# A change to a kernel

A Trainium2 kernel in Tile for eight cores. Each change is traced through the code before it is run; then its result is given, and at the end why.

## The inputs

From the reference program:

~~~python
D_MODEL = 1024
BATCH = 1
SEQ = 512
DEPTH = 2
CHUNK = 64
Q_BLOCK = 128
N_MIXERS = 2
N_RET_LAYERS = (DEPTH + 1) // 2
N_DIFF_LAYERS = DEPTH // 2
MIX_WIDTH = D_MODEL
MEM_LEN = 256
MEM_HEADS = 4
MEM_HEAD_DIM = 64
MEM_WIDTH = MEM_HEADS * MEM_HEAD_DIM
MAIN_WIDTH = MIX_WIDTH - MEM_WIDTH
RET_HEADS = 6
RET_V_DIM = MAIN_WIDTH // RET_HEADS
RET_QK_DIM = RET_V_DIM // 2
DIFF_HEADS = 6
DIFF_HEAD_DIM = MAIN_WIDTH // (2 * DIFF_HEADS)
DIFF_V_DIM = 2 * DIFF_HEAD_DIM
IN_WIDTH = 3 * MAIN_WIDTH + MEM_WIDTH
FFN_DIM = -(-8 * D_MODEL // (3 * 256)) * 256
EPS = 1e-6
kernel_name = 'hybrid_retention_diffattn_block'
_drawn_inputs = setup_float32
def setup_float32(seed: int = 0) -> dict:
    key = jax.random.key(0)
    ks = jax.random.split(key, 24)
    n = jax.random.normal
    f = jnp.float32
    def gain(k, shape):
        return 1.0 + 0.02 * n(k, shape, f)
    return {
        'x': n(ks[0], (BATCH, SEQ, D_MODEL), f),
        'mem': n(ks[1], (BATCH, MEM_LEN, D_MODEL), f),
        'attn_norm_w': gain(ks[2], (DEPTH, D_MODEL)),
        'w_in': n(ks[3], (DEPTH, D_MODEL, IN_WIDTH), f) * D_MODEL ** -0.5,
        'w_out': n(ks[4], (DEPTH, MIX_WIDTH, D_MODEL), f) * MIX_WIDTH ** -0.5,
        'mem_norm_w': gain(ks[5], (D_MODEL,)),
        'w_mem_kv': n(ks[6], (DEPTH, D_MODEL, 2 * MEM_WIDTH), f) * D_MODEL ** -0.5,
        'mem_q_norm_w': gain(ks[7], (DEPTH, MEM_HEAD_DIM)),
        'mem_k_norm_w': gain(ks[8], (DEPTH, MEM_HEAD_DIM)),
        'ret_gn_w': gain(ks[9], (N_RET_LAYERS, RET_HEADS, RET_V_DIM)),
        'diff_q_norm_w': gain(ks[10], (N_DIFF_LAYERS, DIFF_HEAD_DIM)),
        'diff_k_norm_w': gain(ks[11], (N_DIFF_LAYERS, DIFF_HEAD_DIM)),
        'diff_lambda_q1': 0.1 * n(ks[12], (N_DIFF_LAYERS, DIFF_HEAD_DIM), f),
        'diff_lambda_k1': 0.1 * n(ks[13], (N_DIFF_LAYERS, DIFF_HEAD_DIM), f),
        'diff_lambda_q2': 0.1 * n(ks[14], (N_DIFF_LAYERS, DIFF_HEAD_DIM), f),
        'diff_lambda_k2': 0.1 * n(ks[15], (N_DIFF_LAYERS, DIFF_HEAD_DIM), f),
        'diff_subln_w': gain(ks[16], (N_DIFF_LAYERS, DIFF_V_DIM)),
        'ffn_norm_w': gain(ks[17], (DEPTH, D_MODEL)),
        'w_gate_up': n(ks[18], (DEPTH, D_MODEL, 2 * FFN_DIM), f) * D_MODEL ** -0.5,
        'w_down': n(ks[19], (DEPTH, FFN_DIM, D_MODEL), f) * FFN_DIM ** -0.5,
    }
def setup_float32(seed=0):
    import zlib
    import numpy as np
    out = dict(_drawn_inputs(seed))
    spreads = {}
    factors = {'mem_norm_w': 8.0,
     'mem_q_norm_w': 8.0,
     'mem_k_norm_w': 8.0,
     'ret_gn_w': 4.634,
     'diff_q_norm_w': 5.833,
     'diff_k_norm_w': 6.27,
     'diff_lambda_q2': 200.0,
     'diff_subln_w': 109.597,
     'ffn_norm_w': 2.803,
     'diff_lambda_q1': 2.959}
    for name, (base, spread) in spreads.items():
        noise = np.random.default_rng([zlib.crc32(name.encode()), seed]).standard_normal(out[name].shape)
        drawn = base * np.exp(spread * noise) if base else spread * noise
        out[name] = __import__('jax').numpy.asarray(drawn.astype(out[name].dtype))
    for name, factor in factors.items():
        out[name] = (out[name] * factor).astype(out[name].dtype)
    return out
def setup_inputs():
    return {k: jnp.asarray(v).astype(jnp.bfloat16) for k, v in setup_float32(0).items()}
~~~

## The kernel

This version passes the check below. Parts that the changes do not touch are left out, as marked.

~~~python
import math
import numpy as np
import concourse.bass as bass
import concourse.tile as tile
from concourse import mybir
AF = mybir.ActivationFunctionType
OP = mybir.AluOpType
AX = mybir.AxisListType
BF = mybir.dt.bfloat16
FH = mybir.dt.float16
F32 = mybir.dt.float32
ALL = [list(range(8))]
EPS = 1e-6
LAMBDA_INIT = 0.8 - 0.6 * math.exp(-0.3 * 1)
# ... lines 15 to 21 stand in the diff
def _tables():
    a = np.arange(128)[:, None].astype(np.float64)
    b = np.arange(512)[None, :].astype(np.float64)
    dec = np.zeros((8, 128, 512), np.float32)
    bias = np.zeros((8, 128, 512), np.float32)
    for c in range(8):
        h = c % 6
        lg = math.log(1.0 - 2.0 ** (-5.0 - h))
        d = np.exp(lg * np.abs(b - a)) * 64 ** -0.5
        dec[c] = np.where(b // 64 >= a // 64, d, 0.0)
        slope = 2.0 ** (-8.0 * (h + 1) / 6)
        j = b - 384
        bias[c] = np.where(np.floor(j / 64) <= a // 64, -slope * np.abs(a - j), -1e30)
    return dec.astype(np.float16), bias
def kernel(tc, ins, outs):
    nc = tc.nc
    out = outs[0]
    pid = nc.partition_id()
    head = pid % 6
    dec_np, bias_np = _tables()
    dec_d = nc.inline_tensor(dec_np, name="dec_table")
    bias_d = nc.inline_tensor(bias_np, name="bias_table")
    V, S, G, T = nc.vector, nc.scalar, nc.gpsimd, nc.tensor
    NLE = "natural_log_exp_and_others"
    with (
        tc.sbuf_pool(name="wp", bufs=1) as wp,
        tc.sbuf_pool(name="cp", bufs=1) as cp,
        tc.sbuf_pool(name="sp", bufs=2) as sp,
        tc.tile_pool(name="dp", bufs=1, space=bass.MemoryType.DRAM) as dp,
        tc.psum_pool(name="pp", bufs=8) as pp,
    ):
        def ps(dt=F32):
            return pp.tile([128, 512], dt, name="ps", tag="ps")
        def after(inst, prev, sync=False):
# ... lines 56 to 63 stand in the diff
                after(pre, region["pre"])
            region["pre"], region["insts"] = pre, []
        def lut(*a, **k):
            i = S.activation(*a, **k)
# ... lines 68 to 88 stand in the diff
        w_qk0 = wp.tile([128, 8, 128], BF, name="w_qk0")
        w_g0 = wp.tile([128, 8, 128], BF, name="w_g0")
        w_v = [wp.tile([128, 8, 128], BF, name=f"w_v{l}") for l in range(2)]
        w_q1 = wp.tile([128, 8, 128], BF, name="w_q1")
        w_k1 = wp.tile([128, 8, 128], BF, name="w_k1")
        w_qc = [wp.tile([128, 8, 256], BF, name=f"w_qc{l}") for l in range(2)]
        w_mk = [wp.tile([128, 8, 256], BF, name=f"w_mk{l}") for l in range(2)]
        w_mv = [wp.tile([128, 8, 256], BF, name=f"w_mv{l}") for l in range(2)]
        w_o = [wp.tile([128, 8, 1024], BF, name=f"w_o{l}", tag=f"w_o{l}") for l in range(2)]
        w_gt = [wp.tile([128, 8, FF], BF, name=f"w_gt{l}") for l in range(2)]
        w_up = [wp.tile([128, 8, FF], BF, name=f"w_up{l}") for l in range(2)]
        w_dn = [wp.tile([128, 3, 1024], BF, name=f"w_dn{l}") for l in range(2)]
        dec = cp.tile([128, 512], FH, name="dec")
        bias = cp.tile([128, 512], F32, name="bias")
        gate_ev = []
        def dma(dst, src):
            d = nc.sync.dma_start(out=dst, in_=src)
            for g in gate_ev:
                after(d, g, sync=True)
        def load(dst, src, n=1):
# ... lines 109 to 132 stand in the diff
            dma(w_dn[l][0:96, 2, :], ins["w_down"][l, 256:352, :])
        def loads_3():
            load(w_up[0][:], wview("w_gate_up", 0, pid * FF + 2816, FF), 2)
            load_dn(0)
        def loads_4():
            load(w_mk[1][:], wview("w_mem_kv", 1, 0, 256))
            load(w_mv[1][:], wview("w_mem_kv", 1, 256, 256))
            for i, nm in enumerate(["diff_lambda_q1", "diff_lambda_q2", "diff_lambda_k1", "diff_lambda_k2"]):
                dma(lamr[:, i, :], ins[nm][:, :])
            load(w_k1[:], wview("w_in", 1, pid * 128 + 768, 128))
            load(w_q1[:], wview("w_in", 1, pid * 128, 128))
            load(w_v[1][:], wview("w_in", 1, pid * 128 + 1536, 128))
            load(w_qc[1][:], wview("w_in", 1, 2304, 256))
            dma(bias[:], bias_d[bass.ds(pid, 1), :, :].rearrange("a p f -> p (a f)"))
        def loads_5():
            load(w_o[1][:, 0:4], wview("w_out", 1, 0, 1024)[:, 0:4], 2)
        def loads_6():
            load(w_o[1][:, 4:8], wview("w_out", 1, 0, 1024)[:, 4:8], 2)
            load(w_gt[1][:], wview("w_gate_up", 1, pid * FF, FF), 2)
            load(w_up[1][:], wview("w_gate_up", 1, pid * FF + 2816, FF), 2)
            load_dn(1)
        ident_f = cp.tile([128, 128], F32, name="ident_f")
        V.tensor_copy(ident_f[:], ident[:])
        ones = cp.tile([128, 128], BF, name="ones")
        V.memset(ones[:], 1.0)
        bones = cp.tile([128, 128], BF, name="bones")
# ... lines 159 to 162 left out
        V.tensor_copy(bones_f[:], bones[:])
        ones_f = cp.tile([1, 128], F32, name="ones_f")
        V.memset(ones_f[:], 1.0)
        eps = cp.tile([128, 1], F32, name="eps")
        V.memset(eps[:], EPS)
        kz = cp.tile([128, 512], FH, name="kz")
        G.memset(kz[64:128, :], 0.0)
        qbd = cp.tile([128, 2, 128], F32, name="qbd")
        G.memset(qbd[:], 0.0)
        cols = cp.tile([128, 40], F32, name="cols")
        p_c = ps()
        T.matmul(p_c[:, 0:40], vecs[:], ident[0:40, 0:40], start=True, stop=True)
        V.tensor_copy(cols[:], p_c[:, 0:40])
        c2 = cp.tile([128, 8], F32, name="c2")
        def small_cols():
            V.tensor_copy(vec2[0:6, 64:128], vec2[0:6, 0:64])
            p_c2 = ps()
            T.matmul(p_c2[:, 0:8], vec2[0:8, :], ident[0:8, 0:8], start=True, stop=True)
            V.tensor_copy(c2[:], p_c2[:, 0:8])
# ... lines 182 to 188 stand in the diff
            lsum = cp.tile([1, 2], F32, name="lsum")
            V.tensor_reduce(lsum[:], lprod[:], AX.X, OP.add)
            lut(lsum[:], lsum[:], AF.Exp)
            lam1 = cp.tile([1, 1], F32, name="lam1")
            V.tensor_tensor(lam1[:], lsum[:, 1:2], lsum[:, 0:1], OP.subtract)
# ... lines 194 to 200 stand in the diff
        def norm_T(px, n, wcol, want_lo, nm, h=None, hl=None):
            p3 = px.rearrange("p (a b) -> p a b", a=8)
            sq = sp.tile([128, 8, n], BF, name="sq" + nm, tag="sq")
            S.activation(sq[:], p3, AF.Square)
            xw = sp.tile([128, 8, n], F32, name="xw" + nm, tag="xw", bufs=1)
            V.tensor_tensor(xw[:], p3, wcol.unsqueeze(2).broadcast_to([128, 8, n]), OP.mult)
            p = ps()
            for k in range(8):
                T.matmul(p[:, 0:n], ones[:], sq[:, k, :], start=k == 0, stop=k == 7)
            rs = sp.tile([128, n], F32, name="rso" + nm, tag="rso")
            rstd_of(rs[:], p[:, 0:n], 1024)
            h = h or sp.tile([128, 8, n], FH, name="h" + nm, tag="hown")
            rb = rs[:, :].unsqueeze(1).broadcast_to([128, 4, n])
            for g in (0, 4):
                V.tensor_tensor(h[:, g:g + 4, :], xw[:, g:g + 4, :], rb, OP.mult)
            if not want_lo:
                return h, None
            hl = hl or sp.tile([128, 8, n], FH, name="hl" + nm, tag="hlo", bufs=1)
# ... lines 219 to 222 left out
        def exchange(pairs, stream=None, **kw):
            with tc.collective(replica_groups=ALL, shared_outs=[d for d, _ in pairs], sems=len(pairs), stream=stream) as cc:
                incs = []
                for sem, (d, s) in zip(cc.sems, pairs):
                    incs.append(cc.remote_dma_broadcast_einops(d, s, remote_sem=sem, **kw))
                for sem, inc, (d, s) in zip(cc.sems, incs, pairs):
                    cc.wait_inc(sem, inc, acquire=[d])
                gate_ev[:] = [cc.triggers[0]]
        def gather_h(h):
            hh = [sp.tile([128, 8, 4, 64], FH, name=f"hT{g}", tag=f"hT{g}", bufs=1) for g in range(2)]
            exchange([(hh[g][:], h[:, 4 * g:4 * g + 4, :]) for g in range(2)], repeat="R p k f -> S p R k f")
            return lambda k: hh[k // 4][:, :, k % 4, :]
# ... lines 235 to 238 left out
        def mem_norm():
            p = ps()
            for k in range(8):
                T.matmul(p[:, k * 32:(k + 1) * 32], mem_own[:, k * 128:(k + 1) * 128], ident[0:32, 0:32], start=True, stop=True)
            norm_T(p[:, 0:256], 32, cols[:, 32:40], True, "m", memh, meml)
        def mem_k(l):
            pk = ps()
            for hp in range(2):
                for k in range(8):
                    for i, m in enumerate((memh, meml)):
                        T.matmul(pk[:, hp * 32:(hp + 1) * 32], w_mk[l][:, k, hp * 128:(hp + 1) * 128], m[:, k, :],
                                 start=k == 0 and i == 0, stop=k == 7 and i == 1)
            sq = sp.tile([128, 64], F32, name="sqm", tag="sqm", bufs=1)
            S.activation(sq[:], pk[:, 0:64], AF.Square)
            p2 = ps()
            T.matmul(p2[:, 0:64], bones_f[:], sq[:], start=True, stop=True)
            rs = sp.tile([128, 64], F32, name="rsm", tag="rsm", bufs=1)
            rstd_of(rs[:], p2[:, 0:64], 64)
            ks = sp.tile([128, 64], F32, name="ks", tag="ks", bufs=1)
            V.scalar_tensor_tensor(ks[:], pk[:, 0:64], c2[:, 4 + l:5 + l], rs[:], OP.mult, OP.mult)
            return ks
        def mem_v(l):
            pv = ps()
            for k in range(8):
                T.matmul(pv[0:32, 0:256], memh[:, k, :], w_mv[l][:, k, :], start=k == 0, stop=k == 7)
            vs = sp.tile([32, 256], FH, name="vs", tag="vs", bufs=1)
            V.tensor_copy(vs[:], pv[0:32, 0:256])
            return vs
        def mem_share(l, ks, vs):
            vd = dp.tile([256, 256], FH, name=f"vd{l}")
            with tc.collective(replica_groups=ALL, shared_outs=[mk[l][:], vd[:]], sems=2, stream="mem") as cc:
                i0 = cc.remote_dma_broadcast_einops(mk[l][:], ks[:].rearrange("p (a f) -> p a f", a=2), remote_sem=cc.sems[0], repeat="R p a f -> S p R a f")
                i1 = cc.remote_dma_broadcast_einops(vd[:], vs[:], remote_sem=cc.sems[1], repeat="R p f -> S (R p) f")
                cc.wait_inc(cc.sems[0], i0, acquire=[mk[l][:]])
                cc.wait_inc(cc.sems[1], i1, acquire=[vd[:]])
                gate_ev[:] = [cc.triggers[0]]
            nc.scalar.dma_start(out=mv[l][:], in_=vd[:].rearrange("(t p) f -> p t f", p=128))
        def mem_q(l, h, hl):
            pq = ps()
            for hp in range(2):
                for k in range(8):
                    for i, m in enumerate((h, hl)):
                        T.matmul(pq[:, hp * 64:(hp + 1) * 64], w_qc[l][:, k, hp * 128:(hp + 1) * 128], m[:, k, :],
                                 start=k == 0 and i == 0, stop=k == 7 and i == 1)
            sq = sp.tile([128, 128], F32, name="sqq", tag="sqq", bufs=1)
            S.activation(sq[:], pq[:, 0:128], AF.Square)
            p2 = ps()
            T.matmul(p2[:, 0:128], bones_f[:], sq[:], start=True, stop=True)
            rs = sp.tile([128, 128], F32, name="rsq", tag="rsq", bufs=1)
            rstd_of(rs[:], p2[:, 0:128], 64)
            for hh in range(2):
                a, b = hh * 64, hh * 64 + 64
                V.scalar_tensor_tensor(qbd[a:b, :, a:b], pq[a:b, 0:128].rearrange("p (a b) -> p a b", a=2),
                                       c2[a:b, 2 + l:3 + l], rs[a:b, :].rearrange("p (a b) -> p a b", a=2), OP.mult, OP.mult)
        def mem_scores(l):
            p_s = ps()
            for hp in range(2):
                T.matmul(p_s[:, hp * 256:(hp + 1) * 256], qbd[:, hp, :], mk[l][:, :, hp, :], start=True, stop=True)
            nm = sp.tile([128, 2], F32, name="nm", tag="nmm")
            V.tensor_reduce(nm[:], p_s[:].rearrange("p (a b) -> p a b", a=2), AX.X, OP.max, negate=True)
            P = sp.tile([128, 2, 256], FH, name="Pm", tag="Pm", bufs=1)
            sm = sp.tile([128, 2], F32, name="sm", tag="smm")
            for hp in range(2):
                lut(P[:, hp, :], p_s[:, hp * 256:(hp + 1) * 256], AF.Exp, bias=nm[:, hp:hp + 1], accum_out=sm[:, hp:hp + 1])
            return P, sm
        def mem_out(l, P, sm):
            V.reciprocal(sm[:], sm[:])
            dg = sp.tile([128, 2, 128], FH, name="dgm", tag="dgm")
# ... lines 307 to 309 left out
            for hp in range(2):
                for jt in range(2):
                    i = hp * 2 + jt
                    T.matmul(p_t[:, i * 128:(i + 1) * 128], P[:, hp, jt * 128:(jt + 1) * 128], dg[:, hp, :], start=True, stop=True)
            PT = sp.tile([128, 512], FH, name="PTm", tag="PTm", bufs=1)
            S.copy(PT[:], p_t[:])
            p_o = ps()
            for hp in range(2):
                for jt in range(2):
                    i = hp * 2 + jt
                    T.matmul(p_o[:, hp * 128:(hp + 1) * 128], mv[l][:, jt, hp * 128:(hp + 1) * 128], PT[:, i * 128:(i + 1) * 128],
                             start=jt == 0, stop=jt == 1)
            om = sp.tile([128, 2, 64], FH, name="om", tag="om")
            for hh in range(2):
                a, b = hh * 64, hh * 64 + 64
                V.tensor_copy(om[a:b, :, :], p_o[a:b, 0:256].rearrange("p (a b) -> p a b", a=2)[:, :, a:b])
            return om
        def project(ws, hr, order):
            pw = [ps() for _ in ws]
            for i, g in order:
# ... lines 330 to 407 stand in the diff
                for c in range(2):
# ... lines 409 to 463 stand in the diff
            pu = [None] * 3
            def mms(p, w, m, g):
                n = min(128, FF - m * 128)
                for k in range(4 * g, 4 * g + 4):
                    T.matmul(p[0:n, :], w[:, k, m * 128:m * 128 + n], hr(k), start=k == 0, stop=k == 7)
            def gate(m):
                n = min(128, FF - m * 128)
                sl = sp.tile([128, 512], FH, name="sl", tag="sg")
                lut(sl[0:n, :], pg[m][0:n, :], AF.Silu)
                return sl
            def mult(m, sl):
                n = min(128, FF - m * 128)
                V.tensor_tensor(act[0:n, m, :], pu[m][0:n, :], sl[0:n, :], OP.mult)
            pg[0], pu[0], pg[1], pu[1] = ps(), ps(), ps(), ps()
            mms(pg[0], w_gt[l], 0, 0)
            mms(pu[0], w_up[l], 0, 0)
            mms(pg[1], w_gt[l], 1, 0)
            mms(pg[0], w_gt[l], 0, 1)
            sl = gate(0)
            mms(pu[0], w_up[l], 0, 1)
            mult(0, sl)
            mms(pg[1], w_gt[l], 1, 1)
            sl = gate(1)
            mms(pu[1], w_up[l], 1, 0)
            mms(pu[1], w_up[l], 1, 1)
            mult(1, sl)
            pg[2], pu[2] = ps(), ps()
            for g in range(2):
                mms(pg[2], w_gt[l], 2, g)
            sl = gate(2)
# ... lines 494 to 506 stand in the diff
                            T.matmul(pd[i][:], w_dn[l][0:n, m, ct * 128:(ct + 1) * 128], act[0:n, m, :], start=m == 0, stop=m == 2)
                        if 2 in ms:
                            src = pd[i][:].rearrange("p (r c) -> p r c", r=8)
                            if i % 2 == 0:
                                V.tensor_copy(snd[g][:, :, i, :], src)
                            else:
                                S.copy(snd[g][:, :, i, :], src)
            exchange([(rcv[g][:], snd[g][:].rearrange("p r c f -> p r (c f)")) for g in range(2)], rearrange="R p S f -> S p R f")
            if l == 0:
                loads_5()
            for g in range(2):
# ... lines 518 to 553 stand in the diff
            if l == 0:
# ... lines 555 to 561 stand in the diff
        for g in range(2):
            V.tensor_copy(xf[:, g * 4:(g + 1) * 4, :].rearrange("p a b -> p (a b)"), p_x[:, g * 256:(g + 1) * 256])
            p = ps()
            for i in range(4):
                T.transpose(p[0:64, i * 128:(i + 1) * 128], xf[:, g * 4 + i, :], ident_f[:])
            V.tensor_copy(ob[:, g * 4:(g + 1) * 4, :].rearrange("p a b -> p (a b)"), p[0:64, :])
        exchange([(oall[:, g], ob[:, g * 4:(g + 1) * 4, :].rearrange("p a b -> p (a b)")) for g in range(2)], repeat="R p f -> S p R f")
        for g in range(2):
            (nc.sync if g == 0 else nc.scalar).dma_start(
                out=out[0][:, g * 512:(g + 1) * 512].rearrange("(r p) d -> p r d", p=64), in_=oall[:, g])
~~~

## The check

Each version is built for the chip and then run in the instruction-level simulator with its race detector on. The run must end, and the outputs must be finite and agree with the reference within bounds. A version can fail by a data race, a semaphore race, a deadlock, NaN or inf, wrong values, a read of memory that it has not written, or a refusal by the build. The simulator fills memory that was never written with NaN and refuses most reads of bytes that still belong to an earlier tile. Tile gives a tile its slot at its first write; tiles of one tag take their slots in the order in which the code first writes them, while other ready work may be reordered; a deadlock over slots is found when the kernel is built. The race detector takes semaphore waits and drains, with what follows from them, as order. Queue order serves between TensorE's matmuls and transposes, except in the row-tile case below; on another engine it does not order a compute instruction's write after an earlier compute instruction's read, whatever the distance. It also counts as data races, when nothing orders them, two engines on one PSUM bank and 32-partition quadrant, reads included; two matmuls from different row tiles of one tiling mode into one bank and quadrant; and two Pool instructions in which different Q7 cores both read or both write the same 16 partitions, the cores being counted from each operand's start partition. A wait on an engine's compute instruction covers its earlier compute instructions. Most reads of SBUF or PSUM bytes last written under another tensor's name are refused, padding included.

## Change 1, to the kernel above

~~~diff
--- before.py
+++ after.py
@@ -15,7 +15,6 @@
 FF = 352
 def input_shard_spec():
     return {
-        "x": (None, ("core_a", "core_b", "hbm"), None),
         "mem": (None, ("core_a", "core_b", "hbm"), None),
         "w_down": (None, ("core_a", "core_b", "hbm"), None),
     }
@@ -56,8 +55,8 @@
             cls = mybir.DependencyClass.Sync if sync else mybir.DependencyClass.NoSync
             tc.add_manual_dep(inst.ins, prev.ins.name, mybir.DependencyInfo(cls, mybir.DependencyReason.DATA), reason="order")
         region = {"pre": None, "insts": []}
-        def table(silu):
-            pre = S.preload_act_table(AF.Silu) if silu else S.preload_act_table_set(NLE)
+        def table(name):
+            pre = S.preload_act_table(AF.Silu) if name == "silu" else S.preload_act_table_set(name)
             for i in region["insts"]:
                 after(pre, i)
             if region["pre"] is not None:
@@ -68,21 +67,26 @@
             after(i, region["pre"])
             region["insts"].append(i)
             return i
-        table(False)
+        table(NLE)
         ident = cp.tile([128, 128], FH, name="ident")
         G.memset(ident[:], 1.0)
         G.affine_select(out=ident[:], in_=ident[:], pattern=[[-1, 128]], compare_op=OP.is_equal,
                         fill=0.0, base=0, channel_multiplier=1)
-        x_own = cp.tile([64, 1024], BF, name="x_own")
+        ident_b = cp.tile([128, 128], BF, name="ident_b")
+        V.tensor_copy(ident_b[:], ident[:])
+        x_own = sp.tile([64, 1024], BF, name="x_own", tag="act", bufs=1)
+        xf = [sp.tile([128, 2, 1024], BF, name=f"xf{i}", tag=f"rcv{i}", bufs=1) for i in range(2)]
+        xT = [sp.tile([128, 4, 512], FH, name=f"xTf{g}", tag=f"hT{g}", bufs=1) for g in range(2)]
         mem_own = cp.tile([32, 1024], BF, name="mem_own")
         vecs = cp.tile([40, 128], BF, name="vecs")
         vec2 = cp.tile([32, 128], BF, name="vec2")
         V.memset(vec2[:], 0.0)
         lamr = cp.tile([1, 4, 64], BF, name="lamr")
-        nc.sync.dma_start(out=x_own[:], in_=ins["x"][0])
         nc.scalar.dma_start(out=vecs[0:16, :], in_=ins["attn_norm_w"][:, :].flatten().rearrange("(a b) -> a b", b=128))
         nc.scalar.dma_start(out=vecs[16:32, :], in_=ins["ffn_norm_w"][:, :].flatten().rearrange("(a b) -> a b", b=128))
         nc.scalar.dma_start(out=vecs[32:40, :], in_=ins["mem_norm_w"][:].rearrange("(a b) -> a b", b=128))
+        for t in range(4):
+            nc.sync.dma_start(out=xf[t // 2][:, t % 2, :], in_=ins["x"][0, t * 128:(t + 1) * 128, :])
         nc.sync.dma_start(out=mem_own[:], in_=ins["mem"][0])
         def wview(name, l, c0, n):
             return ins[name][l, :, bass.ds(c0, n)].rearrange("(k p) c -> p k c", p=128)
@@ -109,24 +113,24 @@
             k = dst.shape[1] // n
             for i in range(n):
                 dma(dst[:, i * k:(i + 1) * k], src[:, i * k:(i + 1) * k])
-        load(w_mk[0][:], wview("w_mem_kv", 0, 0, 256))
-        load(w_g0[:], wview("w_in", 0, pid * 128 + 1536, 128))
         load(w_qk0[:, :, 0:64], wview("w_in", 0, pid * 64, 64))
         load(w_qk0[:, :, 64:128], wview("w_in", 0, pid * 64 + 384, 64))
-        def loads_1():
-            dma(vec2[2:4, 0:64], ins["mem_q_norm_w"][:, :])
-            dma(vec2[4:6, 0:64], ins["mem_k_norm_w"][:, :])
-            dma(vec2[0:1, 0:64], ins["diff_q_norm_w"][:, :])
-            dma(vec2[1:2, 0:64], ins["diff_k_norm_w"][:, :])
-            dma(vec2[6:7, :], ins["ret_gn_w"][0, bass.ds(head, 1), :])
-            dma(vec2[7:8, :], ins["diff_subln_w"][:, :])
-            load(w_v[0][:], wview("w_in", 0, pid * 128 + 768, 128))
-            load(w_qc[0][:], wview("w_in", 0, 2304, 256))
-            load(w_mv[0][:], wview("w_mem_kv", 0, 256, 256))
-            dma(dec[:], dec_d[bass.ds(pid, 1), :, :].rearrange("a p f -> p (a f)"))
-            load(w_o[0][:, 0:4], wview("w_out", 0, 0, 1024)[:, 0:4], 2)
+        dma(dec[:], dec_d[bass.ds(pid, 1), :, :].rearrange("a p f -> p (a f)"))
+        load(w_v[0][:], wview("w_in", 0, pid * 128 + 768, 128))
+        nc.scalar.dma_start(out=vec2[2:4, 0:64], in_=ins["mem_q_norm_w"][:, :])
+        nc.scalar.dma_start(out=vec2[4:6, 0:64], in_=ins["mem_k_norm_w"][:, :])
+        nc.scalar.dma_start(out=vec2[0:1, 0:64], in_=ins["diff_q_norm_w"][:, :])
+        nc.scalar.dma_start(out=vec2[1:2, 0:64], in_=ins["diff_k_norm_w"][:, :])
+        nc.scalar.dma_start(out=vec2[7:8, :], in_=ins["diff_subln_w"][:, :])
+        dma(vec2[6:7, :], ins["ret_gn_w"][0, bass.ds(head, 1), :])
+        dma(x_own[:], ins["x"][0, bass.ds(pid * 64, 64), :])
+        load(w_mk[0][:], wview("w_mem_kv", 0, 0, 256))
+        load(w_mv[0][:], wview("w_mem_kv", 0, 256, 256))
+        load(w_qc[0][:], wview("w_in", 0, 2304, 256))
+        load(w_g0[:], wview("w_in", 0, pid * 128 + 1536, 128))
         def loads_2():
-            load(w_o[0][:, 4:8], wview("w_out", 0, 0, 1024)[:, 4:8], 2)
+            load(w_o[0][:], wview("w_out", 0, 0, 1024), 4)
+        def loads_2b():
             load(w_gt[0][:], wview("w_gate_up", 0, pid * FF, FF), 2)
         def load_dn(l):
             dma(w_dn[l][:, 0:2, :], ins["w_down"][l, 0:256, :].rearrange("(k p) c -> p k c", p=128))
@@ -182,7 +186,9 @@
             V.tensor_scalar(c2[:, 7:8], c2[:, 7:8], 1.0 - LAMBDA_INIT, None, OP.mult)
             V.tensor_scalar(c2[:, 0:1], c2[:, 0:1], 0.125, None, OP.mult)
             V.tensor_scalar(c2[:, 2:4], c2[:, 2:4], 0.125, None, OP.mult)
-        neglam = cp.tile([128, 1], F32, name="neglam")
+            V.tensor_scalar(c2[:, 6:7], c2[:, 6:7], 0.5, None, OP.mult)
+        onelam = cp.tile([128, 2], F32, name="onelam")
+        V.memset(onelam[:, 0:1], 1.0)
         def make_lambda():
             lprod = cp.tile([1, 2, 64], F32, name="lprod")
             V.tensor_tensor(lprod[:], lamr[:, 0:2, :], lamr[:, 2:4, :], OP.mult)
@@ -194,7 +200,7 @@
             V.tensor_scalar(lam1[:], lam1[:], -LAMBDA_INIT, None, OP.add)
             p_l = ps()
             T.matmul(p_l[:, 0:1], ones_f[:], lam1[:], start=True, stop=True)
-            V.tensor_copy(neglam[:], p_l[:, 0:1])
+            V.tensor_copy(onelam[:, 1:2], p_l[:, 0:1])
         def rstd_of(dst, ss, n):
             lut(dst, ss, AF.Ln, bias=eps[0:dst.shape[0], :], scale=1.0 / n)
             lut(dst, dst, AF.Exp, scale=-0.5)
@@ -330,78 +336,142 @@
                 for k in range(4 * g, 4 * g + 4):
                     T.matmul(pw[i][:], ws[i][:, k, :], hr(k), start=k == 0, stop=k == 7)
             return pw
-        def flip_v(p):
-            vT = sp.tile([128, 512], FH, name="vT", tag="vT", bufs=1)
-            S.copy(vT[:], p[:])
-            p2 = ps(FH)
-            for t in range(4):
-                T.transpose(p2[:, t * 128:(t + 1) * 128], vT[:, t * 128:(t + 1) * 128], ident[:])
-            v = sp.tile([128, 512], FH, name="v", tag="v", bufs=1)
-            V.tensor_copy(v[:], p2[:])
-            return v
-        def head_norm(po, wcol, gate, dst, n=256):
+        def head_rs(po, n=256, tail=()):
             sq = sp.tile([128, n], BF, name="sqh", tag="sqh")
             S.activation(sq[:], po, AF.Square)
             p2 = ps()
-            T.matmul(p2[:, 0:n], ones[:], sq[:], start=True, stop=True)
+            T.matmul(p2[:, 0:n], ones[:], sq[:], start=True, stop=not tail, skip_group_check=bool(tail))
+            for i, e in enumerate(tail):
+                T.matmul(p2[:, i * 128:(i + 1) * 128], e.broadcast_to([128, 128]), ident_f[:], start=False,
+                         stop=i == len(tail) - 1, skip_group_check=True)
             rs = sp.tile([128, n], F32, name="rsh", tag="rsh")
-            rstd_of(rs[:], p2[:, 0:n], 128)
-            if gate is None:
-                V.scalar_tensor_tensor(dst, po, wcol, rs[:], OP.mult, OP.mult)
+            if tail:
+                lut(rs[:], p2[:, 0:n], AF.Ln, scale=1.0 / 128)
+                lut(rs[:], rs[:], AF.Exp, scale=-0.5)
             else:
-                o1 = sp.tile([128, n], FH, name="o1", tag="o1")
-                V.scalar_tensor_tensor(o1[:], po, wcol, rs[:], OP.mult, OP.mult)
-                V.tensor_tensor(dst, o1[:], gate, OP.mult)
-        def retention(hr, send, mem_h):
-            ks = mem_k(0)
-            pg, pqk, pv = project([w_g0, w_qk0, w_v[0]], hr, [(0, 0), (1, 0), (0, 1), (1, 1), (2, 0), (2, 1)])
-            sg = sp.tile([128, 512], FH, name="sg", tag="sg")
-            lut(sg[:], pg[:], AF.Silu)
-            table(False)
-            vs = mem_v(0)
-            mem_share(0, ks, vs)
-            loads_2()
+                rstd_of(rs[:], p2[:, 0:n], 128)
+            return rs
+        def head_norm(po, wcol, dst):
+            rs = head_rs(po)
+            V.scalar_tensor_tensor(dst, po, wcol, rs[:], OP.mult, OP.mult)
+        def embed():
+            ss = cp.tile([128, 4], F32, name="ss")
+            junk = sp.tile([128, 1024], BF, name="junk", tag="sq")
+            for t in range(4):
+                src = xf[t // 2][:, t % 2, :]
+                p = pp.tile([128, 8, 128], BF, name="psx", tag="ps")
+                for k in range(8):
+                    T.transpose(p[:, k, :], src[:, k * 128:(k + 1) * 128], ident_b[:])
+                ts = slice(t * 128, (t + 1) * 128)
+                V.tensor_tensor(xT[0][:, :, ts], p[:, 0:4, :], cols[:, 0:4].unsqueeze(2).broadcast_to([128, 4, 128]), OP.mult)
+                V.tensor_tensor(xT[1][:, 0:2, ts], p[:, 4:6, :], cols[:, 4:6].unsqueeze(2).broadcast_to([128, 2, 128]), OP.mult)
+                for k in (6, 7):
+                    S.activation(xT[1][:, k - 4, ts], p[:, k, :], AF.Copy, scale=cols[:, k:k + 1])
+                S.activation(junk[:], src, AF.Square, accum_out=ss[:, t:t + 1])
+            rs4 = cp.tile([128, 4], F32, name="rs4")
+            rs2 = cp.tile([128, 4], F32, name="rs2")
+            e4 = cp.tile([128, 4], F32, name="e4")
+            lut(rs4[:], ss[:], AF.Ln, bias=eps[:], scale=1.0 / 1024)
+            lut(rs2[:], rs4[:], AF.Exp, scale=-1.0)
+            lut(rs4[:], rs4[:], AF.Exp, scale=-0.5)
+            G.tensor_scalar(e4[:], ss[:], 128 * EPS / 1024, 128 * EPS * EPS, OP.mult, OP.add)
+            return rs4, rs2, e4
+        def retention(send):
+            hr = lambda k: xT[k // 4][:, k % 4, :]
+            rs4, rs2, e4 = embed()
+            (pqk,) = project([w_qk0], hr, [(0, 0), (0, 1)])
+            mem_norm()
             qk = sp.tile([128, 512], FH, name="qk", tag="qk", bufs=1)
             V.tensor_copy(qk[:], pqk[:])
             S.copy(kz[0:64, :], pqk[64:128, :])
-            v = flip_v(pv)
+            pv = ps()
+            for t in range(4):
+                for k in range(8):
+                    T.matmul(pv[:, t * 128:(t + 1) * 128], hr(k)[:, t * 128:(t + 1) * 128], w_v[0][:, k, :], start=k == 0, stop=k == 7)
+            v = sp.tile([128, 512], FH, name="v", tag="v", bufs=1)
+            S.copy(v[:], pv[:])
             pss = []
             for t in range(4):
                 n = 512 - 128 * t
                 p_s = ps()
                 T.matmul(p_s[:, 0:n], kz[:, t * 128:(t + 1) * 128], qk[:, t * 128:512], start=True, stop=True)
                 pss.append(p_s)
-            po = ps()
+            small_cols()
+            ks = mem_k(0)
+            sTs = []
             for t in range(4):
                 n = 512 - 128 * t
                 sT = sp.tile([128, 512], FH, name="sT", tag="sT")
-                V.tensor_tensor(sT[:, 0:n], pss[t][:, 0:n], dec[:, 0:n], OP.mult)
+                V.scalar_tensor_tensor(sT[:, 0:n], pss[t][:, 0:n], rs2[:, t:t + 1], dec[:, 0:n], OP.mult, OP.mult)
+                sTs.append(sT)
+                if t == 0:
+                    po = ps()
                 T.matmul(po[:, t * 128:512], v[:, t * 128:(t + 1) * 128], sT[:, 0:n], start=t == 0, stop=t == 3)
-            mem_q(0, *mem_h)
+            vs = mem_v(0)
+            mem_share(0, ks, vs)
+            loads_2()
+            rsh = [head_rs(po[:, g * 256:(g + 1) * 256], tail=[e4[:, 2 * g + i:2 * g + i + 1] for i in range(2)]) for g in range(2)]
+            p_x = ps()
+            for k in range(8):
+                T.matmul(p_x[:, k * 64:(k + 1) * 64], x_own[:, k * 128:(k + 1) * 128], ident[0:64, 0:64], start=True, stop=True)
+            x0 = sp.tile([128, 512], F32, name="x0", tag="xT")
+            S.copy(x0[:], p_x[:])
+            h, hl = norm_T(p_x[:], 64, cols[:, 0:8], True, "a")
+            mem_q(0, h, hl)
+            p_r = ps()
+            for t in range(4):
+                T.matmul(p_r[:, t * 128:(t + 1) * 128], rs4[:, t:t + 1].broadcast_to([128, 128]), ident_f[:], start=True, stop=True)
+            rsb = sp.tile([128, 512], F32, name="rsb", tag="rs5")
+            S.copy(rsb[:], p_r[:])
+            (pg,) = project([w_g0], hr, [(0, 0), (0, 1)])
+            z = sp.tile([128, 512], F32, name="z", tag="sc", bufs=3)
+            V.tensor_tensor(z[:], pg[:], rsb[:], OP.mult)
+            table("exp_and_others")
+            th = sp.tile([128, 512], F32, name="th", tag="sc", bufs=3)
+            lut(th[:], z[:], AF.Tanh, scale=0.5)
+            o1 = sp.tile([128, 512], FH, name="o1", tag="sg")
             for g in range(2):
                 c = slice(g * 256, g * 256 + 256)
-                head_norm(po[:, c], c2[:, 6:7], sg[:, c], send[:, c])
-            return mem_out(0, *mem_scores(0))
-        def block_norm(p, wcol, dsts):
-            sq = sp.tile([128, 512], BF, name="sqb", tag="sq")
-            S.activation(sq[:], p[:], AF.Square)
-            p2 = ps()
-            T.matmul(p2[:], bones[:], sq[:], start=True, stop=True)
-            rs = sp.tile([128, 512], F32, name="rsb", tag="rs5")
-            rstd_of(rs[:], p2[:], 64)
-            for a, b, d in dsts:
-                V.scalar_tensor_tensor(d[a:b, :], p[a:b, :], wcol[a:b, :], rs[a:b, :], OP.mult, OP.mult)
+                V.scalar_tensor_tensor(o1[:, c], po[:, c], c2[:, 6:7], rsh[g][:], OP.mult, OP.mult)
+            V.scalar_tensor_tensor(z[:], th[:], 1.0, z[:], OP.add, OP.mult)
+            V.tensor_tensor(send[:], o1[:], z[:], OP.mult)
+            mP = mem_scores(0)
+            table(NLE)
+            return x0, mem_out(0, *mP)
         def diffattn(hr, send, mem_h):
             mem_q(1, *mem_h)
-            pk, pq, pv = project([w_k1, w_q1, w_v[1]], hr, [(0, 0), (1, 0), (0, 1), (1, 1), (2, 0), (2, 1)])
+            pk, pq = ps(), ps()
+            def proj(p, w, g):
+                for k in range(4 * g, 4 * g + 4):
+                    T.matmul(p[:], w[:, k, :], hr(k), start=k == 0, stop=k == 7)
+            def bsum(p):
+                sq = sp.tile([128, 512], BF, name="sqb", tag="sq")
+                S.activation(sq[:], p[:], AF.Square)
+                return sq
+            def brs(sq):
+                p2 = ps()
+                T.matmul(p2[:], bones[:], sq[:], start=True, stop=True)
+                rs = sp.tile([128, 512], F32, name="rsb", tag="rs5")
+                rstd_of(rs[:], p2[:], 64)
+                return rs
+            proj(pk, w_k1, 0)
+            proj(pq, w_q1, 0)
+            proj(pk, w_k1, 1)
+            sqk = bsum(pk)
+            proj(pq, w_q1, 1)
+            sqq = bsum(pq)
+            rk = brs(sqk)
+            pv = ps()
+            proj(pv, w_v[1], 0)
+            rq = brs(sqq)
+            proj(pv, w_v[1], 1)
             kT = sp.tile([128, 512], FH, name="kT", tag="qk", bufs=1)
-            block_norm(pk, c2[:, 1:2], [(0, 128, kT)])
+            V.scalar_tensor_tensor(kT[:], pk[:], c2[:, 1:2], rk[:], OP.mult, OP.mult)
+            vT = sp.tile([128, 512], FH, name="vT", tag="vT", bufs=1)
+            S.copy(vT[:], pv[:])
             qn = sp.tile([128, 512], FH, name="qn", tag="qn", bufs=1)
-            block_norm(pq, c2[:, 0:1], [(0, 128, qn)])
-            v = flip_v(pv)
-            mP = mem_scores(1)
-            make_lambda()
-            order = (3, 2, 1, 0)
+            for c in (slice(256, 512), slice(0, 256)):
+                V.scalar_tensor_tensor(qn[:, c], pq[:, c], c2[:, 0:1], rq[:, c], OP.mult, OP.mult)
             scs = {}
             def scores(t):
                 n = 128 * (t + 1)
@@ -409,55 +479,69 @@
                     p = ps()
                     T.matmul(p[:, 0:n], qn[64 * c:64 * c + 64, t * 128:(t + 1) * 128], kT[64 * c:64 * c + 64, 0:n], start=True, stop=True)
                     scs[t, c] = p
+            nm = sp.tile([128, 8], F32, name="nmd", tag="nm", bufs=1)
+            sm = sp.tile([128, 8], F32, name="smd", tag="sm", bufs=1)
+            Ps = {}
             def soft(t):
                 n = 128 * (t + 1)
-                nm = sp.tile([128, 2], F32, name="nmd", tag="nm")
-                sm = sp.tile([128, 2], F32, name="smd", tag="sm")
-                P = sp.tile([128, 2, 512], FH, name="Pd", tag="Pd")
+                P = sp.tile([128, 2, 512], FH, name="Pd", tag="Pd", bufs=3)
                 for c in range(2):
+                    i = 2 * t + c
                     sc = sp.tile([128, 512], F32, name="sc", tag="sc", bufs=3)
-                    V.tensor_tensor_reduce(sc[:, 0:n], scs[t, c][:, 0:n], bias[:, 512 - n:512], -1.0, 3.0e38, OP.add, OP.min, nm[:, c:c + 1])
-                    lut(P[:, c, 0:n], sc[:, 0:n], AF.Exp, bias=nm[:, c:c + 1], scale=-1.0, accum_out=sm[:, c:c + 1])
-                return P, sm
-            def diag(sm):
-                V.reciprocal(sm[:], sm[:])
-                V.tensor_tensor(sm[:, 1:2], sm[:, 1:2], neglam[:], OP.mult)
-                dg = sp.tile([128, 2, 128], FH, name="dgd", tag="dgm")
+                    V.tensor_tensor_reduce(sc[:, 0:n], scs[t, c][:, 0:n], bias[:, 512 - n:512], -1.0, 3.0e38, OP.add, OP.min, nm[:, i:i + 1])
+                    lut(P[:, c, 0:n], sc[:, 0:n], AF.Exp, bias=nm[:, i:i + 1], scale=-1.0, accum_out=sm[:, i:i + 1])
+                Ps[t] = P
+            def flip(t):
+                n = 128 * (t + 1)
+                P = Ps[t]
+                dg = sp.tile([128, 2, 128], FH, name="dgd", tag="dgd")
+                r = sp.tile([128, 2], F32, name="rr", tag="rr")
+                V.reciprocal(r[:], sm[:, 2 * t:2 * t + 2])
+                V.tensor_tensor(r[:], onelam[:], r[:], OP.mult)
                 for c in range(2):
-                    G.tensor_scalar(dg[:, c, :], ident[:], sm[:, c:c + 1], None, OP.mult)
-                return dg
-            def flip(t, P, dg):
-                n = 128 * (t + 1)
+                    V.tensor_scalar(dg[:, c, :], ident[:], r[:, c:c + 1], None, OP.mult)
                 p_a = ps()
                 for jt in range(t + 1):
                     for c in range(2):
                         T.matmul(p_a[:, jt * 128:(jt + 1) * 128], P[:, c, jt * 128:(jt + 1) * 128], dg[:, c, :], start=c == 0, stop=c == 1)
                 aT = sp.tile([128, 512], FH, name="aT", tag="sT")
-                V.tensor_copy(aT[:, 0:n], p_a[:, 0:n])
-                return aT
+                return p_a, aT
             def pv_mm(t, po, aT):
                 o = (t % 2) * 128
                 for jt in range(t + 1):
                     T.matmul(po[:, o:o + 128], v[:, jt * 128:(jt + 1) * 128], aT[:, jt * 128:(jt + 1) * 128],
                              start=jt == 0, stop=jt == t)
             scores(3)
+            p2 = ps(FH)
+            for t in range(4):
+                T.transpose(p2[:, t * 128:(t + 1) * 128], vT[:, t * 128:(t + 1) * 128], ident[:])
+            v = sp.tile([128, 512], FH, name="v", tag="v", bufs=1)
             scores(2)
-            prev = None
+            soft(3)
+            S.copy(v[:], p2[:])
+            scores(1)
+            soft(2)
+            pa3, aT3 = flip(3)
+            V.tensor_copy(aT3[:], pa3[:])
+            soft(1)
+            scores(0)
+            mP = mem_scores(1)
+            pa2, aT2 = flip(2)
             po = ps()
-            for i, t in enumerate(order):
-                P, sm = soft(t)
-                if i + 2 < 4:
-                    scores(order[i + 2])
-                dg = diag(sm)
-                aT = flip(t, P, dg)
-                pv_mm(t, po, aT)
-                if t in (2, 0):
-                    c = slice((t // 2) * 256, (t // 2) * 256 + 256)
-                    head_norm(po[:, 0:256], c2[:, 7:8], None, send[:, c])
-                    po = ps()
-                if t == 2:
-                    om = mem_out(1, *mP)
-            return om
+            pv_mm(3, po, aT3)
+            S.copy(aT2[:, 0:384], pa2[:, 0:384])
+            soft(0)
+            pv_mm(2, po, aT2)
+            pa1, aT1 = flip(1)
+            S.copy(aT1[:, 0:256], pa1[:, 0:256])
+            pa0, aT0 = flip(0)
+            po2 = ps()
+            pv_mm(1, po2, aT1)
+            V.tensor_copy(aT0[:, 0:128], pa0[:, 0:128])
+            pv_mm(0, po2, aT0)
+            head_norm(po[:, 0:256], c2[:, 7:8], send[:, 256:512])
+            head_norm(po2[:, 0:256], c2[:, 7:8], send[:, 0:256])
+            return mem_out(1, *mP)
         def ffn(l, hr, p_x, after_up=None):
             act = sp.tile([128, 3, 512], FH, name="act", tag="act", bufs=1)
             pg = [None] * 3
@@ -494,13 +578,13 @@
             for g in range(2):
                 mms(pu[2], w_up[l], 2, g)
             mult(2, sl)
-            table(False)
+            table(NLE)
             rcv = [sp.tile([128, 8, 256], FH, name=f"rcv{g}", tag=f"rcv{g}", bufs=1) for g in range(2)]
             snd = [sp.tile([128, 8, 4, 64], FH, name=f"snd{g}", tag=f"snd{g}", bufs=1) for g in range(2)]
             for g in range(2):
                 pd = [ps() for _ in range(4)]
-                for ms in ((0, 1), (2,)):
-                    for i in range(4):
+                for ms, cts in (((0, 1), range(4)), ((2,), range(4))) if g == 0 else [((0, 1, 2), (i,)) for i in range(4)]:
+                    for i in cts:
                         ct = g * 4 + i
                         for m in ms:
                             n = min(128, FF - m * 128)
@@ -518,36 +602,34 @@
                 for r in range(8):
                     T.matmul(p_x[:, g * 256:(g + 1) * 256], ident[:], rcv[g][:, r, :], start=False, stop=r == 7 and g == 1, skip_group_check=True)
             if l == 0:
-                mem_share(1, mem_k(1), mem_v(1))
-        p_x = ps()
-        for k in range(8):
-            T.matmul(p_x[:, k * 64:(k + 1) * 64], x_own[:, k * 128:(k + 1) * 128], ident[0:64, 0:64], start=True, stop=True)
+              mem_share(1, mem_k(1), mem_v(1))
+              make_lambda()
+        p_x = None
         for l in range(2):
-            h, hl = norm_T(p_x[:], 64, cols[:, 8 * l:8 * l + 8], True, "a")
-            hr = gather_h(h)
-            xT = sp.tile([128, 512], F32, name="xT", tag="xT")
-            after(S.copy(xT[:], p_x[:]), region["insts"][-1])
+            send = sp.tile([128, 512], FH, name="send", tag="send", bufs=1)
             if l == 0:
-                loads_1()
-                mem_norm()
-                small_cols()
-                table(True)
+                xT_own, om = retention(send)
             else:
+                h, hl = norm_T(p_x[:], 64, cols[:, 8:16], True, "a")
+                hr = gather_h(h)
+                xT_own = sp.tile([128, 512], F32, name="xT", tag="xT")
+                after(S.copy(xT_own[:], p_x[:]), region["insts"][-1])
                 loads_6()
-            p_y = ps()
-            T.matmul(p_y[:], ident_f[:], xT[:], start=True, stop=False, skip_group_check=True)
-            send = sp.tile([128, 512], FH, name="send", tag="send", bufs=1)
-            om = (retention if l == 0 else diffattn)(hr, send, (h, hl))
+                om = diffattn(hr, send, (h, hl))
             orx = sp.tile([128, 8, 64], FH, name="orx", tag="orx", bufs=1)
             exchange([(orx[:], send[:].rearrange("p (r f) -> p r f", r=8))], rearrange="R p S f -> S p R f")
             if l == 0:
+                loads_2b()
                 loads_3()
-            for kk in (6, 7, 0, 1, 2, 3, 4, 5):
+            p_y = ps()
+            T.matmul(p_y[:], ident_f[:], xT_own[:], start=True, stop=False, skip_group_check=True)
+            order = (0, 1, 2, 3, 4, 5, 6, 7) if l == 0 else (6, 7, 0, 1, 2, 3, 4, 5)
+            for kk in order:
                 for ct in range(8):
                     T.matmul(p_y[:, ct * 64:(ct + 1) * 64], w_o[l][:, kk, ct * 128:(ct + 1) * 128],
-                             om[:, kk - 6, :] if kk >= 6 else orx[:, kk, :], start=False, stop=kk == 5, skip_group_check=True)
+                             om[:, kk - 6, :] if kk >= 6 else orx[:, kk, :], start=False, stop=kk == order[-1], skip_group_check=True)
             h2, _ = norm_T(p_y[:], 64, cols[:, 16 + 8 * l:24 + 8 * l], False, "f")
-            table(True)
+            table("silu")
             x2 = sp.tile([128, 512], F32, name="x2", tag="xT")
             after(S.copy(x2[:], p_y[:]), region["pre"])
             hr2 = gather_h(h2)
@@ -555,7 +637,7 @@
                 loads_4()
             p_x = ps()
             T.matmul(p_x[:], ident_f[:], x2[:], start=True, stop=False, skip_group_check=True)
-            ffn(l, hr2, p_x)
+            rcv = ffn(l, hr2, p_x)
         xf = sp.tile([128, 8, 64], F32, name="xf", tag="xT")
         ob = sp.tile([64, 8, 128], BF, name="ob", tag="hlo", bufs=1)
         oall = wp.tile([64, 2, 8, 512], BF, name="oall", tag="w_o0")
~~~

### Trace

1. The hunks in diff order.
 - Shard spec: `x` becomes whole on each core.
 - `table(name)`: takes a set name.
 - Head: `ident_b`; `x_own` moves to tag `act`; `xf` uses tags `rcv0/1`, `xT` uses `hT0/1`; x is loaded in four DMAs.
 - Loads: `loads_1` is unrolled before the loops, and `loads_2b` is split off.
 - `small_cols`: `c2[:, 6:7]` is halved. `neglam` becomes `onelam[:, 1:2]`.
 - Layer 0: `embed`, `head_rs` with `tail`, and a new `retention`.
 - Layer 1: `diffattn` reordered; `Pd` bufs 3, tags `dgd`, `rr`, `nm`/`sm` of eight columns.
 - FFN: loop shape in the down projection; `make_lambda` moved. Main loop: `p_y` comes later, with a new `order`.

2. Input x. `ins["x"][0, t * 128:(t + 1) * 128, :]` runs t=0..3 and covers rows 0..511 of the unsharded input. `x_own` takes `bass.ds(pid * 64, 64)`, at most rows 448..511. Both are in bounds, and every byte of `xf` and of `x_own` is written by DMA under its own name before the transposes.

3. Do the shared tags fit? `xf` is 2·1024·2 = 4096 bytes, and `rcv` is 8·256·2 = 4096. `xT` is 4·512·2 = 4096, as is `hT`. `x_own` is 2048 against `act` at 3072. `rcv` is first written in `ffn`, after the last `xf` read in `embed`; `act` after `p_x`; `hT` after the `pg` projection. Remote writes into those slots go through `shared_outs`, so release precedes them. SBUF growth is about 2 KiB on `junk`, 2 KiB on `Pd` and 1 KiB on `dgd`, less `x_own` and `o1`. It is small.

4. `embed`. `psx` is 8·128·2 = 2048 bytes, one bank. The transposes have bf16 input, identity and output, with unit step and even runs. VectorE then reads columns k=0..5 and ScalarE k=6,7 of the same bank. Would that collide? They access one Tile tensor, and Tile serialises a same-bank pair of engines within a tensor. The writes cover `xT[0][:, 0:4]`, `xT[1][:, 0:2]` and `xT[1][:, 2:4]`, leaving no hole.

5. `rs4`, `rs2`, `e4`. `ss` gets columns 0..3 from `accum_out`. The Ln goes to `rs4`; `rs2` is Exp(-Ln); then `rs4` is overwritten by Exp(-0.5 Ln). The overwrite follows a ScalarE read of `rs4`, a WAR which Tile tracks. `e4` on Pool reads and writes SBUF only, with both operands starting at partition 0.

6. Is the algebra right with unnormalised x? Key and value each carry rs_a, and `rs2` supplies rs_a squared in `sT`. The query factor rs_b is missing, so po holds o/rs_b. The head norm becomes po/sqrt(mean(po²)+eps/rs_b²), and eps/rs_b² = eps·(ss/1024+eps). Times 128 this is `128 * EPS / 1024`·ss + `128 * EPS * EPS`, exactly `e4`, and the later `scale=1.0 / 128` divides it back. The tail matmul gives sum_k e[k]·ident[k,j] = e[j], added in columns i*128 for tokens 2g+i. It matches the 256-column group g.

7. Does the tail add or overwrite? The first matmul has `start=True` over 256 columns and sets their bits. The tails use `start=False` inside those columns, so they add. The Trainium skill's PSUM page states that a matmul without first_mm accumulates where the bit is set. fp32 after bf16 in one group is arithmetic in an fp32 bank.

8. V is now produced untransposed: lhsT `hr(k)[:, t*128:...]`, rhs `w_v[0][:, k, :]`, output [token, vdim] at column t*128. Each t starts after the previous t's last k, so the cleared bits of finished columns matter to no later add. For t=3, columns 384..511. `pv_mm`-style use as lhsT in `po` fits [token, vdim].

9. Gate. `rsb[:, t*128+j]` = rs4[j,t], and z = pg·rsb. silu(z) = 0.5·z·(1+tanh(z/2)); the 0.5 sits in `c2[:, 6:7]`, scaled in `small_cols` before use. Tanh and the memory Exp run under `exp_and_others`; the Trainium skill's ScalarE page puts both functions in that set. Ln calls come either before it or after `table(NLE)`, tied by `after`.

10. PSUM slots in `retention`, 8 in all. At the widest: four `pss`, then `p_c2`, `pk`, `p2`, then `po`. The old `pqk`, `pv` and norm tiles are released by `qk`, `kz`, `v` and the norm. `pss[t]` is freed by `sT`. `po` lives until `o1`, while `p2`, `p_x`, `pq`, `p_r`, `pg` each drain without a later tile. `rsh` has two buffers for two live tiles. No slot cycle arises.

11. Is something read before arrival? `vec2` rows 0..7: memset, then scalar-queue and sync-queue DMAs, all traced before `small_cols`. `lamr` comes in `loads_4`, before `make_lambda`. `dec`, `w_v[0]`, `w_g0`, `w_mk[0]` are loaded up front. `w_o[0]` is loaded whole in `loads_2`, and gate/up in `loads_2b`/`loads_3`, before `ffn`.

12. `diffattn` slots, first-write order: s3a s3b p2 s2a s2b s1a s1b pa3 s0a s0b ps pa2 po pa1 pa0 po2. The ninth, s0a, can take s3a's slot, freed by `soft(3)`; s0b can take s3b's. ps can take p2's, freed by the `v` copy; pa2 and po can take s2a's and s2b's, freed by `soft(2)`; and pa1 and pa0 can take s1a's and s1b's, freed by `soft(1)`. po2 can take pa3's, freed by the aT3 copy. `Pd` for t=0 needs P3, read in `flip(3)`, earlier. `sT` bufs 2: aT1 needs aT3 after `pv_mm(3)`, aT0 needs aT2 after `pv_mm(2)`; both precede in code. This closes without a cycle.

13. `nm`/`sm` columns 2t and 2t+1 are written in `soft(t)`; those of `nm` are read there too, those of `sm` in `flip(t)`; none is read unwritten. `onelam` column 0 is memset, and column 1 comes from `make_lambda`, traced at the end of layer 0's FFN, before `flip`. The two row tiles in `scores` go to separate `ps` tiles.

14. Main loop. `p_y` starts with `ident_f`, and every later matmul is `start=False`; for l=0 stop falls on kk=7 and for l=1 on kk=5. `om` is indexed `kk - 6`. In layer 1 `region["insts"][-1]` exists because `norm_T` has just added to the region. `rcv = ffn(...)` holds None and is never used. The final `xf` rebinding follows all calls of `embed`.

15. Weighing. No fault followed from any line. The riskiest new accesses are the reuse of `hT`/`rcv` slots for local x data ahead of remote writes, closed by `shared_outs` and tile release, and the eps tail, closed by step 6. Residual risk lies in builder handling of the zero-step fp32 stationary operand and the left-out lines. The forecast is a pass.

Verdict before the run: it passes the check (chance of passing: 77 in 100).

### Result

The version passed the check.

## Why change 1 passed

A near version deadlocked:

~~~text
concourse.bass_interp.DeadlockException: Deadlock detected!
Tile xwm_293 (needed by I-294, InstTensorTensor from kernel.py::212) is waiting for a slot of tag 'xw' of pool 'sp' (bufs=1); all of that tag's slots are held by x_own_121.
Tile sT_416 (needed by I-417, InstTensorScalarPtr from kernel.py::405) is waiting for a slot of tag 'sT' (without tag= or offset=, a tile's tag is its name) of pool 'sp' (bufs=2); all of that tag's slots are held by sT_409, sT_413.
If the tiles on a line above must be live at the same time, raise bufs= for their tag or give some of them another tag.
[cut]
~~~

From that version to this one (the hunks that bear on the fault; 3 others are left out):

~~~diff
--- before.py
+++ after.py
@@ -75,5 +75,5 @@
         ident_b = cp.tile([128, 128], BF, name="ident_b")
         V.tensor_copy(ident_b[:], ident[:])
-        x_own = sp.tile([64, 1024], BF, name="x_own", tag="xw", bufs=1)
+        x_own = sp.tile([64, 1024], BF, name="x_own", tag="act", bufs=1)
         xf = [sp.tile([128, 2, 1024], BF, name=f"xf{i}", tag=f"rcv{i}", bufs=1) for i in range(2)]
         xT = [sp.tile([128, 4, 512], FH, name=f"xTf{g}", tag=f"hT{g}", bufs=1) for g in range(2)]
~~~

The easiest place to break is the slot that `x_own` borrows. It is read only by the `p_x` matmuls in `retention`, after `mem_norm`, `small_cols`, `mem_k`, `mem_v` and `head_rs` in code order. The line `tag="act"` keeps this right: the next tile of that tag is first written in `ffn`, after those matmuls.

The near version wrote `tag="xw"`, and `norm_T` inside `mem_norm` needs that single slot for `xwm`. The message says so: "Tile xwm_293 ... all of that tag's slots are held by x_own_121".

The rest of the cycle is read from the code. `xwm` yields `memh`, and `pk` in `mem_k` needs `memh`. The `p_x` tile shares tag `ps` and comes after `pk` in first-write order. So `x_own` cannot be released until `xwm` exists.

The second line, `sT_416` waiting on `sT_409` and `sT_413`, is likely a consequence: their `po` matmuls also queue behind `pk` for first write.

The deciding rule comes from the check text: tiles of one tag are first written in code order, and such a deadlock is found at build. No program resulted, so nothing reached a chip.

The trace in hindsight. The forecast was right. Step 3 decided it with "`act` after `p_x`", though the borrowed slot was never set against `mem_norm`'s `xw`.

Step 10 is false in "`p_x`, `pq`, `p_r`, `pg` each drain without a later tile": `pq` is read with `rs`, which comes from `p2`, a later `ps` tile. `po`, `pq` and `p2` hold three of eight slots there, so no cycle follows.

Step 3's "so release precedes them" for remote writes rests on the builder, not on a printed line. The pass settles that doubt for the simulator, and likewise step 15's doubt about the broadcast fp32 stationary operand being accepted by the build.

To carry over. When a change puts a long-lived tile into another tile's single-buffer tag, find that tag's next first write and check that every read of the long-lived tile can finish before it, including the PSUM tiles those reads need in code order.
